# Three mixing and feed-forward layers with linear, sparse, memory and delta-rule attention

A Trainium2 kernel in Tile, and a series of changes to it. Each change is traced through the code, then its result is given.

The kernel keeps the activations in eight SBUF tiles `self.x` and passes them through phases `a` to `cf`, each with its own SBUF pool and its own PSUM pool of tagged buffers. Weights arrive by DMA through the rotating tags `raw`, `whi` and `wlo`, and each projection sums three matmuls over high and low parts in PSUM. In phase `a`, `merge` advances the generator `gla` beside `fill_a`, and `on` gives `fill_a` the tags `f` and `mm` in place of `s` and `aux`. TensorE writes PSUM, while VectorE, ScalarE and GpSimd do the elementwise work and the copies. No semaphore is written by hand: the order follows from the data dependencies and from the slots of each tag.

## The inputs

The reference program's inputs, by name, type and shape:

~~~text
x: float32 [1, 512, 1024]
mem: float32 [1, 256, 1024]
g_mix: float32 [2, 1024]
g_ffn: float32 [2, 1024]
g_mem: float32 [2, 1024]
w_mem_kv: float32 [2, 1024, 1024]
w_up: float32 [2, 1024, 5632]
conv_w: float32 [2, 3, 2816]
conv_b: float32 [2, 2816]
w_down: float32 [2, 2816, 1024]
a_w_in: float32 [1, 1024, 2064]
a_w_alpha: float32 [1, 16, 256]
a_b_alpha: float32 [1, 256]
a_g_head: float32 [1, 128]
a_w_out: float32 [1, 1024, 1024]
g_kv: float32 [1024]
w_kv: float32 [1024, 768]
pe_k: float32 [32, 64]
pe_v: float32 [32, 64]
w_ck1: float32 [2048, 256]
w_ck2: float32 [256, 64]
w_cv1: float32 [2048, 256]
w_cv2: float32 [256, 64]
b_w_in: float32 [1, 1024, 1048]
b_w_out: float32 [1, 1024, 1024]
g_final: float32 [1024]
w_norm_mix_2: float32 [1, 1024]
w_mix_in_2: float32 [1, 1024, 3592]
w_sconv_2: float32 [1, 3, 256]
w_gdn_conv_2: float32 [1, 4, 1536]
gdn_a_log_2: float32 [1, 4]
gdn_dt_bias_2: float32 [1, 4]
w_gdn_norm_2: float32 [1, 128]
w_mix_out_2: float32 [1, 1024, 1024]
w_norm_ffn_2: float32 [1, 1024]
w_ffn_up_2: float32 [1, 1024, 5632]
w_ffn_conv_2: float32 [1, 3, 5632]
w_ffn_down_2: float32 [1, 2816, 1024]
w_norm_final_2: float32 [1024]
~~~

## The kernel

This version passes the check below. Parts that the changes do not touch are left out, as marked.

~~~python
import math
from contextlib import contextmanager
import numpy as np
import concourse.bacc as bacc
import concourse.bass as bass
import concourse.tile as tile
from concourse import mybir
from concourse.bass_utils import run_bass_kernel_spmd
F32 = mybir.dt.float32
F32R = mybir.dt.float32r
AF = mybir.ActivationFunctionType
ALU = mybir.AluOpType
AX = mybir.AxisListType
PSUM = bass.MemoryType.PSUM
P = 128
T = 512
D = 1024
KC = 8
FF = 2816
NJ = FF // P
EPS = 1e-6
CHUNKS = ((0, 6), (6, 12), (12, 17), (17, 22))
NEG = -1.0e30
def unit_list():
    u = []
    full = tuple(range(KC))
    def f(key, src, l, cols):
        u.append((key, src, l, full, cols, P))
    def t(key, src, l, cols):
        u.append((key + (0,), src, l, (0, 1, 2, 3), cols, len(cols)))
        u.append((key + (1,), src, l, (4, 5, 6, 7), cols, len(cols)))
# ... lines 32 to 83 left out
def unit_map():
    m, off = {}, 0
    for key, src, l, kcs, cols, width in unit_list():
        m[key] = (off, len(kcs), width)
        off += P * len(kcs) * width
    return m, off
VEC = (("gmix", 16), ("gffn", 16), ("gmem", 16), ("gkv", 8), ("gfin", 8), ("wn2", 8), ("wf2", 8),
       ("wfin2", 8), ("cw", 132), ("cb", 44), ("fc2", 132), ("sconv", 6), ("gconv", 48),
       ("ghead", 1), ("gdnn", 1), ("pek", 16), ("pev", 16), ("alog", 16), ("dtb", 16))
CST = (("ident", 128), ("masks", 1024), ("tri", 128), ("strict", 128), ("nlow", 128),
       ("nones", 128), ("negm", 128))
CPH = (("mlev", 1152), ("alibi", 512), ("cdist", 128), ("qsc", 4))
SMALL = (("walpha", 256), ("wck2", 128), ("wcv2", 128))
def offsets(spec):
    m, o = {}, 0
    for n, w in spec:
        m[n] = (o, w)
        o += w
    return m, o
# ... lines 103 to 137 left out
def layout(inp):
# ... lines 139 to 149 left out
    rep = lambda a: np.broadcast_to(np.tile(np.asarray(a, np.float32).reshape(-1), 4)[None, :], (P, 16))
# ... lines 151 to 170 left out
class Net:
    def __init__(self, tc, ins, out):
        self.tc, self.nc, self.ins, self.out = tc, tc.nc, ins, out
        nc = self.nc
        self.V, self.A, self.G, self.PE = nc.vector, nc.scalar, nc.gpsimd, nc.tensor
        self.umap = unit_map()[0]
        self.voff, self.nv = offsets(VEC)
        self.coff, self.ncst = offsets(CST)
        self.n = 0
        self.flip = 0
        pool = lambda name, bufs, **k: tc.tile_pool(name=name, bufs=bufs, **k)
        self.pools = (pool("keep", 1), pool("wpool", 3), pool("xr", 16), pool("tiny", 4))
        self.stag, self.ptag = "s", "aux"
    def __enter__(self):
        self.keep, self.wpool, self.xr, self.tiny = [p.__enter__() for p in self.pools]
        return self
    def __exit__(self, *a):
        for p in reversed(self.pools):
            p.__exit__(*a)
    @contextmanager
    def phase(self, name, sbuf, psum):
        self.sbufs, self.pbufs = sbuf, psum
        with self.tc.tile_pool(name=name + "_s", bufs=1, reuse_waits="tile") as self.scr, \
                self.tc.tile_pool(name=name + "_p", bufs=1, space=PSUM, reuse_waits="tile") as self.ps:
            yield
    @contextmanager
    def stream(self, stag, ptag):
        old = self.stag, self.ptag
        self.stag, self.ptag = stag, ptag
        yield
        self.stag, self.ptag = old
    def on(self, stag, ptag, gen):
        it = iter(gen)
        while True:
            with self.stream(stag, ptag):
                try:
                    next(it)
                except StopIteration as e:
                    return e.value
            yield
    def name(self, s):
        self.n += 1
        return f"{s}{self.n}"
    def s(self, shape=(P, T), tag=None, bufs=None):
        tag = tag or self.stag
        return self.scr.tile(list(shape), F32, tag=tag, name=self.name(tag), bufs=bufs or self.sbufs[tag])
    def r(self, shape=(P, T), tag=None, bufs=None):
        return self.s(shape, tag, bufs).bitcast(F32R)
    def xsplit(self, src, gain):
        h = self.xr.tile([P, T], F32R, tag="xr", name=self.name("xh"))
        l = self.xr.tile([P, T], F32R, tag="xr", name=self.name("xl"))
        return self.split(src, gain, pair=(h, l))
    def t(self, shape, tag="t", bufs=None):
        tag = self.stag + tag
        return self.tiny.tile(list(shape), F32, tag=tag, name=self.name(tag), bufs=bufs)
    def p(self, shape=(P, T), tag=None):
        tag = tag or self.ptag
        return self.ps.tile(list(shape), F32, tag=tag, name=self.name(tag), bufs=self.pbufs[tag])
    def mm(self):
        return self.p(tag="mm")
    def v(self, name, i=0, n=1):
        o = self.voff[name][0] + i
        return self.vec[:, o:o + n]
    def c(self, name):
        o, w = self.coff[name]
        return self.cst[:, o:o + w]
    def phase_const(self, name):
        o, w = offsets(CPH)[0][name]
        t = self.s((P, w), "c_" + name, 1)
        self.nc.sync.dma_start(out=t, in_=self.ins["cph"][:, o:o + w])
        return t
    def setup(self):
        nc, sync = self.nc, self.nc.sync
        self.x = [self.keep.tile([P, T], F32, name=f"x{k}") for k in range(KC)]
        self.vec = self.keep.tile([P, self.nv], F32, name="vec")
        self.small = self.keep.tile([P, 512], F32, name="small")
        self.cst = self.keep.tile([P, self.ncst], F32, name="cst")
        sync.dma_start(out=self.vec, in_=self.ins["vec"])
        for k in range(KC):
            (sync if k % 2 else nc.scalar).dma_start(out=self.x[k], in_=self.ins["xT"][k])
        self.A.dma_start(out=self.cst, in_=self.ins["cst"])
        self.A.dma_start(out=self.small, in_=self.ins["small"])
        self.ident = self.c("ident")
        self.masks = self.c("masks").rearrange("p (l t) -> p l t", l=8)
        self.ones = self.keep.tile([P, 1], F32, name="ones")
        self.G.memset(self.ones, 1.0)
    def weights(self, *key):
        off, nk, width = self.umap[key]
        n = nk * width
        raw = self.wpool.tile([P, 1024], F32, tag="raw", name=self.name("raw"), bufs=4)
        hi = self.wpool.tile([P, 1024], F32R, tag="whi", name=self.name("whi"), bufs=3)
        lo = self.wpool.tile([P, 1024], F32R, tag="wlo", name=self.name("wlo"), bufs=3)
        self.nc.sync.dma_start(out=raw[:, :n], in_=self.ins["wp"][off:off + P * n].rearrange("(p n) -> p n", p=P))
        self.A.activation(out=hi[:, :n], in_=raw[:, :n], func=AF.Copy)
        self.V.tensor_tensor(out=lo[:, :n], in0=raw[:, :n], in1=hi[:, :n].bitcast(F32), op=ALU.subtract)
        view = lambda t: t[:, :n].rearrange("p (k w) -> p k w", k=nk)
        return view(hi), view(lo)
    def acc3(self, out, wh, wl, xh, xl, first, last):
        mm = self.PE.matmul
        mm(out=out, lhsT=wh, rhs=xh, start=first, stop=False)
        mm(out=out, lhsT=wh, rhs=xl, start=False, stop=False)
        mm(out=out, lhsT=wl, rhs=xh, start=False, stop=last)
    def proj(self, key, xs, n=T):
        wh, wl = self.weights(*key)
        ps = self.mm()
        nk = wh.shape[1]
        for k in range(nk):
            self.acc3(ps[:, :n], wh[:, k], wl[:, k], xs[k][0], xs[k][1], k == 0, k == nk - 1)
        return ps
    def proj_tok(self, key, xs, nt):
        ps = [self.p((P, 2, 256), tag="mm") for _ in range(nt // 2)]
        for half in range(2):
            wh, wl = self.weights(*key, half)
            for k in range(4):
                xh, xl = xs[4 * half + k]
                first, last = half == 0 and k == 0, half == 1 and k == 3
                for t in range(nt):
                    sl = slice(t * P, (t + 1) * P)
                    o = ps[t // 2][:, t % 2]
                    fst = first and t % 2 == 0
                    mm = self.PE.matmul
                    mm(out=o, lhsT=xh[:, sl], rhs=wh[:, k], start=fst, stop=False, skip_group_check=True)
                    mm(out=o, lhsT=xh[:, sl], rhs=wl[:, k], start=False, stop=False, skip_group_check=True)
                    mm(out=o, lhsT=xl[:, sl], rhs=wh[:, k], start=False, stop=last, skip_group_check=True)
        return ps
    def split(self, src, gain=None, n=T, lo_eng=None, pair=None):
        h, l = pair or (self.r()[:, :n], self.r()[:, :n])
        if gain is None:
            self.A.activation(out=h, in_=src, func=AF.Copy)
            (lo_eng or self.V).tensor_tensor(out=l, in0=src, in1=h.bitcast(F32), op=ALU.subtract)
        else:
            self.A.activation(out=h, in_=src, func=AF.Copy, scale=gain)
            self.V.scalar_tensor_tensor(out=l, in0=src, scalar=gain, in1=h.bitcast(F32), op0=ALU.mult,
                                        op1=ALU.subtract)
        return h, l
    def table(self):
        self.tc.keep_in_program_order(self.nc.scalar.preload_act_table_set("natural_log_exp_and_others"))
    def sigmoid(self, out, src):
        self.A.activation(out=out, in_=src, func=AF.Abs)
        self.A.activation(out=out, in_=out, func=AF.Exp, scale=-1.0)
        self.A.activation(out=out, in_=out, func=AF.Ln, bias=1.0)
        self.V.scalar_tensor_tensor(out=out, in0=src, scalar=0.0, in1=out, op0=ALU.min, op1=ALU.subtract)
        self.A.activation(out=out, in_=out, func=AF.Exp)
    def silu(self, x, eng=None):
        g = self.s(x.shape)
        self.sigmoid(g, x)
        (eng or self.V).tensor_tensor(out=x, in0=x, in1=g, op=ALU.mult)
    def rsqrt(self, src, shape, scale, eps):
        v, y, w = self.t(shape, "rs_v"), self.t(shape, "rs_y"), self.t(shape, "rs_w")
        self.V.tensor_scalar(out=v, in0=src, scalar1=scale, scalar2=eps, op0=ALU.mult, op1=ALU.add)
        self.A.activation(out=w, in_=v, func=AF.Ln)
        self.A.activation(out=y, in_=w, func=AF.Exp, scale=-0.5)
        self.V.tensor_tensor(out=w, in0=y, in1=y, op=ALU.mult)
        self.V.tensor_tensor(out=w, in0=w, in1=v, op=ALU.mult)
        self.V.tensor_scalar(out=w, in0=w, scalar1=-0.5, scalar2=1.5, op0=ALU.mult, op1=ALU.add)
        o = self.t(shape, "rs_o", bufs=8)
        self.V.tensor_tensor(out=o, in0=y, in1=w, op=ALU.mult)
        return o
    def bcast(self, cols, ps=None):
        ps = self.p() if ps is None else ps
        for t, c in enumerate(cols):
            self.PE.transpose(ps[:, t * P:(t + 1) * P], c.to_broadcast([P, P]), self.ident)
        return ps
# ... lines 334 to 347 left out
    def col_sum(self, acc, n=T):
        ps = self.p()
        for t in range(n // P):
            self.PE.matmul(out=ps[:, t:t + 1], lhsT=acc[:, t * P:(t + 1) * P], rhs=self.ones, start=True, stop=True)
        return ps[:, :n // P]
    def rstd(self, acc, n=T):
        return self.rsqrt(self.col_sum(acc, n), [P, n // P], 1.0 / D, EPS)
    def spread(self, rs, n=T):
        ps = self.bcast([rs[:, t:t + 1] for t in range(n // P)])
        R = self.s()[:, :n]
        self.V.tensor_copy(R, ps[:, :n])
        return R
    def row_rstd(self, sqs, scale, eps):
        n = len(sqs)
        ps = self.p()
        for i, q in enumerate(sqs):
            for t in range(4):
                self.PE.matmul(out=ps[:, t * n + i:t * n + i + 1], lhsT=q[:, t * P:(t + 1) * P], rhs=self.ones,
                               start=True, stop=True)
        return self.rsqrt(ps[:, :4 * n], [P, 4 * n], scale, eps)
    def stack(self, src, g, n=T):
        a, b = slice(64 * g, 64 * g + 64), slice(64 - 64 * g, 128 - 64 * g)
        o = self.r()[:, :n]
        self.A.activation(out=o[a], in_=src[a], func=AF.Copy)
        self.V.tensor_tensor(out=o[b], in0=src[a], in1=o[a].bitcast(F32), op=ALU.subtract)
        return o
    def twice(self, src, g, h, l):
        a, b = slice(64 * g, 64 * g + 64), slice(64 - 64 * g, 128 - 64 * g)
        self.A.activation(out=h[a], in_=src[a], func=AF.Copy)
        self.V.tensor_tensor(out=l[a], in0=src[a], in1=h[a].bitcast(F32), op=ALU.subtract)
        self.A.activation(out=h[b], in_=src[a], func=AF.Copy)
        self.V.tensor_copy(l[b], l[a].bitcast(F32))
    def mem_kv(self, l):
        M = 256
        xs = []
        acc = None
        for k in range(0, KC, 2):
# ... lines 385 to 395 left out
            for i in range(2):
                g = self.v("gmem", 8 * l + k + i)
                x = m[:, i]
                self.A.activation(out=h[:, i], in_=x, func=AF.Copy, scale=g)
                self.V.scalar_tensor_tensor(out=lo[:, i], in0=x, scalar=g, in1=h[:, i].bitcast(F32), op0=ALU.mult,
                                            op1=ALU.subtract)
                xs.append((h[:, i], lo[:, i]))
        if l == 0:
            self.G.tensor_tensor(out=acc[:, :M], in0=acc[:, :M], in1=acc[:, M:], op=ALU.add)
            self.mem_rs = self.keep.tile([P, 2], F32, name="mem_rs")
            self.V.tensor_copy(self.mem_rs, self.rstd(acc, M))
            self.mem_R = self.keep.tile([P, M], F32, name="mem_R")
# ... lines 408 to 416 left out
        for i in range(2):
            ps, = self.proj_tok(("mv", l, i), xs, 2)
            for t in range(2):
                self.A.activation(out=mv[t][:, i * M:(i + 1) * M], in_=ps[:, t], func=AF.Copy,
                                  scale=self.mem_rs[:, t:t + 1])
            yield
        return mk, mv
    def mem_head(self, h, q, mk, mv):
        M = 256
        kT = mk[h // 2][:, h % 2]
        pt = [self.s(), self.s()]
        for half in range(2):
# ... lines 429 to 446 left out
            for m in range(2):
                self.V.tensor_copy(pt[m][:, half * M:(half + 1) * M], pp[:, m])
        po = self.p()
        for m in range(2):
            self.PE.matmul(out=po, lhsT=mv[m][:, h * P:(h + 1) * P], rhs=pt[m], start=m == 0, stop=m == 1)
        return self.split(po)
    def mem_attend(self, l, name, xs, R):
        mk, mv = yield from self.mem_kv(l)
        out = []
        for h in range(4):
            ps = self.proj((name, h), xs)
            q = self.s()
            self.V.scalar_tensor_tensor(out=q, in0=ps, scalar=P ** -0.5, in1=R, op0=ALU.mult, op1=ALU.mult)
            yield
            out.append(self.mem_head(h, q, mk, mv))
            yield
        return out
    def gla(self, xs, R, rs):
        V, A, G, PE = self.V, self.A, self.G, self.PE
# ... lines 466 to 474 left out
            V.scalar_tensor_tensor(out=q[i], in0=ps, scalar=0.125, in1=R, op0=ALU.mult, op1=ALU.mult)
            ps = self.proj(("gk", i), xs)
            k.append(self.s())
            V.tensor_tensor(out=k[i], in0=ps, in1=R, op=ALU.mult)
        la = []
        wal = self.small[:17, 0:256]
        for half in range(2):
            ps = self.p((P, 2, 256))
            for i in range(2):
                t = 2 * half + i
                PE.matmul(out=ps[:, i], lhsT=alr[:17, t * P:(t + 1) * P], rhs=wal, start=True, stop=True)
            e = self.s((P, 2, 256))
            A.activation(out=e, in_=ps, func=AF.Abs)
            A.activation(out=e, in_=e, func=AF.Exp, scale=-1.0)
            A.activation(out=e, in_=e, func=AF.Ln, bias=1.0)
            V.scalar_tensor_tensor(out=e, in0=ps, scalar=0.0, in1=e, op0=ALU.min, op1=ALU.subtract)
            h, lo = self.r((P, 2, 256)), self.r((P, 2, 256))
            A.activation(out=h, in_=e, func=AF.Copy)
            V.tensor_tensor(out=lo, in0=e, in1=h.bitcast(F32), op=ALU.subtract)
            la += [(h[:, i], lo[:, i]) for i in range(2)]
        ml = self.s((P, 9, P), "E").rearrange("p l t -> p (l t)")
        o, w = offsets(CPH)[0]["mlev"]
        self.nc.sync.dma_start(out=ml, in_=self.ins["cph"][:, o:o + w])
        mlev = self.scr.tile([P, 1152], F32R, tag="mlev", name="mlev", bufs=1)
        V.tensor_copy(mlev, ml)
        v = [self.s() for _ in range(4)]
        for i in range(2):
            pss = self.proj_tok(("gv", i), xs, 4)
            for t in range(4):
                A.activation(out=v[t][:, i * 256:(i + 1) * 256], in_=pss[t // 2][:, t % 2], func=AF.Copy,
                             scale=rs[:, t:t + 1])
        yield
        S = [None, None]
        out = self.s((P, 4, T), "go")
        for t in range(4):
            tok = slice(t * P, (t + 1) * P)
            po = [self.p((P, 2, P), "acc") for _ in range(2)]
            Es, els = [], []
            for p in range(2):
                E = self.s((P, 9, P), "E")
                el = self.t([P, 1], "el")
                for g in range(3):
                    ps = self.p((P, 3, P))
                    rhs = mlev[:, g * 384:(g + 1) * 384]
                    sl = slice(p * P, (p + 1) * P)
                    PE.matmul(out=ps, lhsT=la[t][0][:, sl], rhs=rhs, start=True, stop=False)
                    PE.matmul(out=ps, lhsT=la[t][1][:, sl], rhs=rhs, start=False, stop=True)
                    A.activation(out=E[:, 3 * g:3 * g + 3], in_=ps, func=AF.Exp)
                V.tensor_copy(el, E[:, 7, P - 1:])
                for l in range(7):
                    h = 64 >> l
                    f = lambda ap: ap.rearrange("p (b u h) -> p b u h", u=2, h=h)
                    e = f(E[:, l])
                    V.tensor_tensor(out=e[:, :, 1], in0=e[:, :, 1], in1=f(q[p][:, tok])[:, :, 1], op=ALU.mult)
                    G.tensor_tensor(out=e[:, :, 0], in0=e[:, :, 0], in1=f(k[p][:, tok])[:, :, 0], op=ALU.mult)
                V.tensor_tensor(out=E[:, 7], in0=E[:, 7], in1=q[p][:, tok], op=ALU.mult)
                V.tensor_tensor(out=E[:, 8], in0=E[:, 8], in1=k[p][:, tok], op=ALU.mult)
                Es.append(E)
                els.append(el)
                yield
            for hd in range(4):
                p, hh = divmod(hd, 2)
                E = Es[p]
                rows = slice(64 * hh, 64 * hh + 64)
                am = self.s((P, 8, P), "am")
                for g in range(2):
                    ps = self.p((P, 4, P))
                    for l in range(4):
                        lv = 4 * g + l
                        a, b = (E[rows, lv],) * 2 if lv < 7 else (k[p][rows, tok], q[p][rows, tok])
                        PE.matmul(out=ps[:, l], lhsT=a, rhs=b, start=True, stop=True)
                    V.tensor_tensor(out=am[:, 4 * g:4 * g + 4], in0=ps, in1=self.masks[:, 4 * g:4 * g + 4], op=ALU.mult)
                at = self.s((P, P), "at")
                V.tensor_reduce(out=at, in_=am.rearrange("p l t -> p t l"), axis=AX.X, op=ALU.add)
                o = po[hh][:, p]
                PE.matmul(out=o, lhsT=v[t][:, hd * P:(hd + 1) * P], rhs=at, start=True, stop=t == 0)
                if t:
                    PE.matmul(out=o, lhsT=S[p][rows], rhs=E[rows, 7], start=False, stop=True)
                if hh == 0 or t == 3:
                    continue
                pk = self.p((P, P))
                PE.transpose(pk, E[:, 8], ident)
                kt = self.s((P, P), "kt")
                A.activation(out=kt, in_=pk, func=AF.Copy)
                pS = self.p((P, P))
                for i in range(2):
                    PE.matmul(out=pS[64 * i:64 * i + 64], lhsT=kt[:, 64 * i:64 * i + 64],
                              rhs=v[t][:, (2 * p + i) * P:(2 * p + i + 1) * P], start=True, stop=True)
                Sn = self.s((P, P), "S")
                if t == 0:
                    V.tensor_copy(Sn, pS)
                else:
                    V.scalar_tensor_tensor(out=Sn, in0=S[p], scalar=els[p], in1=pS, op0=ALU.mult, op1=ALU.add)
                S[p] = Sn
                yield
            for hh in range(2):
                A.activation(out=out[:, hh::2, tok], in_=po[hh], func=AF.Copy)
        sqs = []
        for h in range(4):
            sq = self.s()
            A.activation(out=sq, in_=out[:, h], func=AF.Square)
            sqs.append(sq)
        rs = self.row_rstd(sqs, 1.0 / P, EPS)
        return [out[:, h] for h in range(4)], [[rs[:, 4 * t + h:4 * t + h + 1] for t in range(4)] for h in range(4)]
    def gated_norm(self, outs, cols, gain, gates):
        cat = []
        for h in range(4):
            pb = self.bcast(cols[h])
            o = outs[h]
            self.V.scalar_tensor_tensor(out=o, in0=o, scalar=gain, in1=pb, op0=ALU.mult, op1=ALU.mult)
            self.V.tensor_tensor(out=o, in0=o, in1=gates[h], op=ALU.mult)
            cat.append(self.split(o, lo_eng=self.G))
        return cat
    def silu_gates(self, name, xs, R):
        out = []
        for i in range(4):
            ps = self.proj((name, i), xs)
            z = self.s()
            self.V.tensor_tensor(out=z, in0=ps, in1=R, op=ALU.mult)
            self.silu(z, self.G)
            out.append(z)
            yield
        return out
    def fill_a(self, xs, R):
        m = yield from self.mem_attend(0, "amq", xs, R)
        yield from self.add_proj("ao", 0, m)
        return (yield from self.silu_gates("gr", xs, R))
    def fill_b(self, xs, R):
        m = yield from self.mem_attend(1, "bmq", xs, R)
        yield from self.add_proj("bo", 0, m)
    def merge(self, *gens, rates=None):
        out, live = [None] * len(gens), list(range(len(gens)))
        while live:
            for i in list(live):
                for _ in range(rates[i] if rates else 1):
                    try:
                        next(gens[i])
                    except StopIteration as e:
                        out[i] = e.value
                        live.remove(i)
                        break
        return out
    def add_proj(self, name, part, cat, done=None):
        for u in range(4):
            wh, wl = self.weights(name, part, u)
            for i in range(2):
                o = 2 * u + i
                ps = self.mm()
                c = slice(i * P, (i + 1) * P)
                for k in range(4):
                    self.acc3(ps, wh[:, k, c], wl[:, k, c], cat[k][0], cat[k][1], k == 0, k == 3)
                self.V.tensor_tensor(out=self.x[o], in0=self.x[o], in1=ps, op=ALU.add)
                if done is not None:
                    done(o)
            yield
    def conv(self, src, taps, width, bias=None, out=None):
        V = self.V
        o = self.s() if out is None else out
        if bias is None:
            V.tensor_scalar(out=o, in0=src[:, 0:T], scalar1=taps(0), scalar2=None, op0=ALU.mult)
        else:
            V.tensor_scalar(out=o, in0=src[:, 0:T], scalar1=taps(0), scalar2=bias, op0=ALU.mult, op1=ALU.add)
        for j in range(1, width):
            V.scalar_tensor_tensor(out=o, in0=src[:, j:j + T], scalar=taps(j), in1=o, op0=ALU.mult, op1=ALU.add)
        return o
    def padded(self, ps, R, width):
        w = width - 1
        t = self.s((P, 520), "pad")
        self.G.memset(t[:, 0:w], 0.0)
        self.V.tensor_tensor(out=t[:, w:w + T], in0=ps, in1=R, op=ALU.mult)
        return t[:, :w + T]
    def ffn(self, b, xs, R, done):
        V, A, G = self.V, self.A, self.G
# ... lines 648 to 664 left out
        def down(ci, gs):
            for o in range(KC):
                ps = self.proj(("dn", b, ci, o), gs)
                V.tensor_tensor(out=self.x[o], in0=self.x[o], in1=ps, op=ALU.add)
                if ci == len(CHUNKS) - 1:
                    done(o)
# ... lines 671 to 678 left out
    def feeder(self, gains, square=True, sq_scale=None):
        st = {"xs": [[] for _ in gains], "acc": None}
        def done(o):
            for i, g in enumerate(gains):
                st["xs"][i].append(self.xsplit(self.x[o], g(o)))
            if not square:
                return
            sq = self.s()
            if sq_scale is None:
                self.A.activation(out=sq, in_=self.x[o], func=AF.Square)
            else:
                self.A.activation(out=sq, in_=self.x[o], func=AF.Square, scale=sq_scale(o))
            if st["acc"] is None:
                st["acc"] = sq
            else:
                self.G.tensor_tensor(out=st["acc"], in0=st["acc"], in1=sq, op=ALU.add)
        return st, done
    def compress(self, kv):
        V, A, PE = self.V, self.A, self.PE
        flat = []
        for src, pe in zip(kv, ("pek", "pev")):
            F = [self.s((P, 8, 64)) for _ in range(2)]
# ... lines 701 to 711 left out
        for u in range(4):
            w = []
            for i in range(2):
                w.append(self.wpool.tile([P, 4, 256], F32, tag="raw", name=self.name("raw"), bufs=4))
# ... lines 716 to 740 left out
    def nsa(self, xs, R, rs):
        V, A, G, PE = self.V, self.A, self.G, self.PE
# ... lines 743 to 763 left out
        VSW = self.s((P, 4, 256), "VSW")
        pss = self.proj_tok(("vsw",), xkv, 4)
        for t in range(4):
            A.activation(out=VSW[:, t], in_=pss[t // 2][:, t % 2], func=AF.Copy, scale=rs[:, t:t + 1])
        yield
        hk, hv = self.compress(kv)
# ... lines 770 to 782 left out
        VC = self.s((64, 64), "VC", 1)
# ... lines 784 to 789 left out
        for t in range(4):
            PE.transpose(pg[:, t], glr[:24, t * P:(t + 1) * P], ident[:24, :24])
        gates = self.s((P, 4, 8, 3), "gates", 1)
        gflat = gates.rearrange("p t h b -> p (t h b)")
        self.sigmoid(gflat, pg.rearrange("p t h -> p (t h)"))
        yield
        def scores(j, Q, qt):
            n = P * (qt + 1)
            tok = slice(qt * P, qt * P + P)
            mx, sm, gs = [self.t([P, 2, 3], x) for x in ("nmx", "nsm", "ngs")]
            ec = self.s((P, 2, 32), "ec", 3)
            es = []
            if qt == 3:
                pc = self.p((P, 2, 32), "S")
                for hh in range(2):
                    PE.matmul(out=pc[:, hh], lhsT=Q[hh][:, tok], rhs=KSh[hh][:, :32], start=True, stop=False)
                    PE.matmul(out=pc[:, hh], lhsT=Q[hh][:, tok], rhs=KSl[hh][:, :32], start=False, stop=True)
            for hh in range(2):
                q = Q[hh][:, tok]
                o = 32 if qt < 3 else 0
                ps = self.p(tag="S")
# ... lines 811 to 829 left out
            V.reciprocal(out=sm, in_=sm)
            V.tensor_tensor(out=gs, in0=sm, in1=gates[:, qt, j::4], op=ALU.mult)
            for hh in range(2):
                for br in range(3):
                    G.tensor_scalar(out=es[hh][br], in0=es[hh][br], scalar1=gs[:, hh, br:br + 1], scalar2=1.0,
                                    op0=ALU.mult, op1=ALU.mult)
            return ec, es
        def values(qt, ec, es, po):
            tok = slice(qt * P, qt * P + P)
            pt = self.p((64, P), "tp")
            PE.transpose(pt, ec.rearrange("p h n -> p (h n)"), ident)
# ... lines 841 to 850 left out
            for hh in range(2):
                r32 = slice(32 * hh, 32 * hh + 32)
                PE.matmul(out=po[64 * hh:64 * hh + 64, tok], lhsT=VC[r32], rhs=ct[r32], start=True, stop=False)
            for br in range(2):
                for st in range(qt + 1):
                    for hh in range(2):
                        c = br * P + 64 * hh
                        PE.matmul(out=po[64 * hh:64 * hh + 64, tok], lhsT=VSW[:, st, c:c + 64],
                                  rhs=pT[2 * br + hh][:, st], start=False, stop=br == 1 and st == qt)
        cat = []
        held = None
        for j in range(4):
# ... lines 863 to 865 left out
            Q = [self.stack(t, hh) for hh in range(2)]
            po = self.p(tag="acc")
            for qt in range(4):
                new = (qt,) + scores(j, Q, qt) + (po,)
                if held is not None:
                    values(*held)
# ... lines 872 to 894 left out
    def stick(self, xs, R, rs):
        V, A, G, PE = self.V, self.A, self.G, self.PE
        low = self.keep.tile([P, 2, P], F32R, name="low")
# ... lines 898 to 902 left out
        for t in range(4):
            A.activation(out=sv[t], in_=pss[t // 2][:, t % 2], func=AF.Copy, scale=rs[:, t:t + 1])
        yield
        cat = []
        for i in range(2):
# ... lines 908 to 913 left out
            yield
            po = self.p(tag="sacc")
            for hh in range(2):
                rows = slice(64 * hh, 64 * hh + 64)
# ... lines 918 to 937 left out
                for j in range(4):
# ... lines 939 to 948 left out
                    G.tensor_tensor(out=z[:, :P], in0=z[:, :P], in1=strict, op=ALU.mult)
                    hd = 2 * i + hh
                    PE.matmul(out=po[rows, P * j:], lhsT=sv[j][:, 64 * hd:64 * hd + 64], rhs=z, start=j == 0,
                              stop=j == 3)
                    yield
            cat.append(self.split(po))
            yield
        return cat
    def gdn_gates(self, xs, R):
        V, A, PE = self.V, self.A, self.PE
# ... lines 959 to 964 left out
        k = lambda n: self.keep.tile([P, 16], F32, name=n)
# ... lines 966 to 989 left out
    def gdn_head(self, h, xs, R, gt):
        V, A, G, PE = self.V, self.A, self.G, self.PE
# ... lines 992 to 1005 left out
        for a in (q, k):
            s = self.s()
            A.activation(out=s, in_=a, func=AF.Square)
            sq.append(s)
        rs = self.row_rstd(sq, 1.0, EPS)
        yield
        pb = self.bcast([rs[:, 2 * t:2 * t + 1] for t in range(4)])
        V.scalar_tensor_tensor(out=q, in0=q, scalar=P ** -0.5, in1=pb, op0=ALU.mult, op1=ALU.mult)
        pb = self.bcast([rs[:, 2 * t + 1:2 * t + 2] for t in range(4)])
        V.tensor_tensor(out=k, in0=k, in1=pb, op=ALU.mult)
        pb = self.bcast([col(beta, c) for c in range(4)])
# ... lines 1017 to 1028 left out
        U, AT = hf(), self.s()
# ... lines 1030 to 1038 left out
        W = hf()
# ... lines 1040 to 1042 left out
        yield
        tok = []
        rest = self.gdn_rest(k, v, q, eg, DT, AT, tok)
        for l in range(5, -1, -1):
            Ul, M, Pt = hf(), hf(), hf()
            for i in range(2):
                G.tensor_tensor(out=c2(Ul[i]), in0=c2(U[i]), in1=mask(l), op=ALU.mult)
                pm = self.p((P, 256))
                two(lambda s: PE.transpose(pm[:, s], W[i][:, s], ident))
                A.activation(out=M[i], in_=pm, func=AF.Copy)
            next(rest, None)
            yield
            for i in range(2):
                pp = self.p((P, 256))
                two(lambda s: PE.matmul(out=pp[:, s], lhsT=Ul[i][:, s], rhs=M[i][:, s], start=True, stop=True))
                A.activation(out=Pt[i], in_=pp, func=AF.Copy)
            yield
            for i in range(2):
# ... lines 1061 to 1063 left out
            yield
        kt, vt = tok
        Wb, wT = hf(), hf()
        row = lambda a, i: a[:, h::4][:, 2 * i:2 * i + 2].unsqueeze(2).to_broadcast([P, 2, P])
        for i in range(2):
            V.tensor_tensor(out=c2(Wb[i]), in0=c2(W[i]), in1=row(beta, i), op=ALU.mult)
            G.tensor_tensor(out=c2(W[i]), in0=c2(W[i]), in1=row(beG, i), op=ALU.mult)
            pw = self.p((P, 256))
            two(lambda s: PE.matmul(out=pw[:, s], lhsT=kt[:, 256 * i + s.start:256 * i + s.stop], rhs=W[i][:, s],
                                    start=True, stop=True))
            A.activation(out=wT[i], in_=pw, func=AF.Copy, scale=-1.0)
        yield
        S = None
        po = self.p(tag="acc")
        for c in range(4):
            s = slice(c * P, c * P + P)
# ... lines 1080 to 1086 left out
            if c < 3:
                vs = self.s((P, P), "vn")
                A.activation(out=vs, in_=pn, func=AF.Copy, scale=col(tail, c))
            yield
            if c < 3:
                pS = self.p((P, P))
                PE.matmul(out=pS, lhsT=kt[:, s], rhs=vs, start=True, stop=True)
                Sn = self.s((P, P), "S")
                if S is None:
                    V.tensor_copy(Sn, pS)
                else:
                    V.scalar_tensor_tensor(out=Sn, in0=S, scalar=col(tot, c), in1=pS, op0=ALU.mult, op1=ALU.add)
            PE.matmul(out=po[:, s], lhsT=vn, rhs=AT[:, s], start=True, stop=S is None)
            if S is not None:
                PE.matmul(out=po[:, s], lhsT=S, rhs=eg[:, s], start=False, stop=True)
            S = Sn
            yield
        o, sq = self.s(), self.s()
        A.activation(out=sq, in_=po, func=AF.Square)
        V.tensor_copy(o, po)
        rs = self.row_rstd([sq], 1.0 / P, EPS)
        return o, [rs[:, t:t + 1] for t in range(4)]
    def gdn_rest(self, k, v, q, eg, DT, AT, out):
        four = lambda f: [f(slice(c * P, c * P + P)) for c in range(4)]
        ps = self.p()
        four(lambda sl: self.PE.matmul(out=ps[:, sl], lhsT=k[:, sl], rhs=q[:, sl], start=True, stop=True))
        self.V.tensor_tensor(out=AT, in0=ps, in1=DT, op=ALU.mult)
        self.G.tensor_tensor(out=eg, in0=eg, in1=q, op=ALU.mult)
        yield
        for a in (k, v):
            ps = self.p()
            four(lambda sl: self.PE.transpose(ps[:, sl], a[:, sl], self.ident))
            out.append(self.s())
            self.A.activation(out=out[-1], in_=ps, func=AF.Copy)
            yield
    def heads(self, xs, R, gt, lag):
        gens = [self.gdn_head(h, xs, R, gt) for h in range(4)]
        out, tick, live = [None] * 4, 0, set(range(4))
        while live:
            for h in range(4):
                if h in live and tick >= lag[h]:
                    try:
                        next(gens[h])
                    except StopIteration as e:
                        out[h] = e.value
                        live.discard(h)
            tick += 1
            yield
        return out
    def fill_c(self, xs, R, rs):
        a = yield from self.stick(xs, R, rs)
        b = yield from self.short_conv(xs, R)
        yield from self.add_proj("mo", 0, b + a)
        return (yield from self.silu_gates("dz", xs, R))
    def run(self):
        V = self.V
        seq = lambda g: self.merge(g)[0]
        with self.phase("a", {"s": 18, "f": 14, "E": 3, "am": 2, "go": 1, "at": 2, "kt": 2, "S": 4}, {"mm": 3, "aux": 3, "acc": 2}):
            self.setup()
            self.table()
            st, done = self.feeder([lambda o: self.v("gmix", o)])
            for o in range(KC):
                done(o)
            xs = st["xs"][0]
            rs = self.rstd(st["acc"])
            R = self.spread(rs)
            (outs, cols), gates = self.merge(self.gla(xs, R, rs), self.on("f", "mm", self.fill_a(xs, R)), rates=(1, 3))
            cat = self.gated_norm(outs, cols, self.v("ghead"), gates)
            st, done = self.feeder([lambda o: self.v("gffn", o)])
            seq(self.add_proj("ao", 1, cat, done))
            rs = self.rstd(st["acc"])
        ffn = {"s": 44, "pad": 4}, {"mm": 6, "aux": 2}
        with self.phase("af", *ffn):
            R = self.spread(rs)
            xs = st["xs"][0]
            st, done = self.feeder([lambda o: self.v("gmix", 8 + o)])
            self.ffn(0, xs, R, done)
            self.table()
            rs = self.rstd(st["acc"])
        with self.phase("b", {"s": 28, "f": 13, "KS": 4, "VSW": 1, "hT": 3},
                        {"mm": 2, "S": 2, "tp": 2, "acc": 1, "aux": 1}):
            R = self.spread(rs)
            xs = st["xs"][0]
            ocat, _ = self.merge(self.nsa(xs, R, rs), self.on("f", "mm", self.fill_b(xs, R)), rates=(2, 3))
            st, done = self.feeder([lambda o: self.v("gffn", 8 + o)])
            seq(self.add_proj("bo", 1, ocat, done))
            rs = self.rstd(st["acc"])
        with self.phase("bf", *ffn):
            R = self.spread(rs)
            gw = self.t([P, 8], "gw", 1)
            V.tensor_tensor(out=gw, in0=self.v("gfin", 0, 8), in1=self.v("wn2", 0, 8), op=ALU.mult)
            xs = st["xs"][0]
            st, done0 = self.feeder([lambda o: gw[:, o:o + 1]])
            st2, done1 = self.feeder([], sq_scale=lambda o: self.v("gfin", o))
            def both(o):
                done0(o)
                done1(o)
            self.ffn(1, xs, R, both)
            self.table()
            r1 = self.rstd(st["acc"])
            t1, t2 = self.t([P, 4], "fin", 2), self.t([P, 4], "fin", 2)
            V.tensor_tensor(out=t1, in0=r1, in1=r1, op=ALU.mult)
            ss = self.col_sum(st2["acc"])
# ... lines 1190 to 1195 left out
        with self.phase("c", sb, {"mm": 3, "aux": 3, "acc": 1, "sacc": 1}):
            R1 = self.spread(r1)
            R = self.spread(t2)
# ... lines 1199 to 1202 left out
            gt = self.gdn_gates(xs, R)
            heads, gates = self.merge(self.heads(xs, R, gt, (0, 10, 20, 30)),
                                      self.on("f", "mm", self.fill_c(xs, R, t2)), rates=(1, 1))
            gcat = self.gated_norm([a[0] for a in heads], [a[1] for a in heads], self.v("gdnn"), gates)
            st, done = self.feeder([lambda o: self.v("wf2", o)])
            seq(self.add_proj("mo", 1, gcat, done))
            rs = self.rstd(st["acc"])
        with self.phase("cf", *ffn):
            R = self.spread(rs)
# ... lines 1212 to 1215 left out
            R = self.spread(self.rstd(st["acc"]))
# ... lines 1217 to 1221 left out
def body(tc, ins, out):
    with Net(tc, ins, out) as net:
        net.run()
def kernel(**inputs):
    arrays = layout(inputs)
    nc = bacc.Bacc("TRN2", target_bir_lowering=False, num_devices=1)
    ins = {n: nc.dram_tensor(n, a.shape, mybir.dt.from_np(a.dtype), kind="ExternalInput").ap()
           for n, a in arrays.items()}
    out = nc.dram_tensor("yT", (KC, P, T), F32, kind="ExternalOutput").ap()
    with tile.TileContext(nc) as tc:
        body(tc, ins, out)
    r = run_bass_kernel_spmd(nc, [arrays], core_ids=[0])
    return np.ascontiguousarray(np.asarray(r.results[0]["yT"]).reshape(D, T).T)[None]
~~~

## The check

Each version is built for the chip and then run in the instruction-level simulator with its race detector on. The run must end, and the outputs must be finite and agree with the reference within bounds. A version can fail by a data race (a PSUM bank conflict among them), a semaphore race, a deadlock, NaN or inf, wrong values, a read of memory that it has not written, or a refusal by the build. The simulator fills memory that was never written with NaN and refuses most reads of bytes that still belong to an earlier tile. Tile gives a tile its slot at its first write; tiles of one tag take their slots in the order in which the code first writes them, while other ready work may be reordered; a deadlock over slots is found when the kernel is built.

## Change 1, to the kernel above

~~~diff
--- before.py
+++ after.py
@@ -508,7 +508,7 @@
         out = self.s((P, 4, T), "go")
         for t in range(4):
             tok = slice(t * P, (t + 1) * P)
-            po = [self.p((P, 2, P), "acc") for _ in range(2)]
+            po = self.p((P, 4, P), "acc")
             Es, els = [], []
             for p in range(2):
                 E = self.s((P, 9, P), "E")
@@ -546,7 +546,7 @@
                     V.tensor_tensor(out=am[:, 4 * g:4 * g + 4], in0=ps, in1=self.masks[:, 4 * g:4 * g + 4], op=ALU.mult)
                 at = self.s((P, P), "at")
                 V.tensor_reduce(out=at, in_=am.rearrange("p l t -> p t l"), axis=AX.X, op=ALU.add)
-                o = po[hh][:, p]
+                o = po[:, hd]
                 PE.matmul(out=o, lhsT=v[t][:, hd * P:(hd + 1) * P], rhs=at, start=True, stop=t == 0)
                 if t:
                     PE.matmul(out=o, lhsT=S[p][rows], rhs=E[rows, 7], start=False, stop=True)
@@ -567,8 +567,7 @@
                     V.scalar_tensor_tensor(out=Sn, in0=S[p], scalar=els[p], in1=pS, op0=ALU.mult, op1=ALU.add)
                 S[p] = Sn
                 yield
-            for hh in range(2):
-                A.activation(out=out[:, hh::2, tok], in_=po[hh], func=AF.Copy)
+            A.activation(out=out[:, :, tok], in_=po, func=AF.Copy)
         sqs = []
         for h in range(4):
             sq = self.s()
@@ -1150,7 +1149,7 @@
             xs = st["xs"][0]
             rs = self.rstd(st["acc"])
             R = self.spread(rs)
-            (outs, cols), gates = self.merge(self.gla(xs, R, rs), self.on("f", "mm", self.fill_a(xs, R)), rates=(1, 3))
+            (outs, cols), gates = self.merge(self.gla(xs, R, rs), self.on("f", "mm", self.fill_a(xs, R)), rates=(1, 2))
             cat = self.gated_norm(outs, cols, self.v("ghead"), gates)
             st, done = self.feeder([lambda o: self.v("gffn", o)])
             seq(self.add_proj("ao", 1, cat, done))
~~~

The change replaces the two `acc` tiles per token block in `gla` with one four-head tile `po`, copies it out in one activation, and lowers the `fill_a` rate in `merge` from 3 to 2. Two things are to be checked: whether no head's `start=True` matmul falls between another head's two matmuls in `po`'s bank, and whether the new interleaving leaves every slot wait satisfiable.

For each `hd` the loop issues the matmul with `rhs=at, start=True, stop=t == 0` and then, under `if t:`, the `S[p][rows]` matmul into the same `o`. Four heads of 128 fp32 columns fill one 2 KiB bank. A `start=True` clears bits and no data, and head `hd + 1`'s follows head `hd`'s second matmul, so every sum stays whole. The slots hold too: at the printed `yield` lines of `fill_a` no `mm` tile is unread, and one `acc` tile per block fits two slots.

`rows` is `slice(64 * hh, 64 * hh + 64)`. For `t` above 0, head 0's `S[p][rows]` matmul uses array rows 0 to 63 and head 1's uses rows 64 to 127, and both write all 128 partitions of `po`'s bank. The Trainium skill, "PSUM — Partial Sum Buffer", leaves synchronizing different row tiles in one bank to software. Between the two, PE waits for head 1's `at`, which depends on head 1's mask matmuls into `ps`. Those need nothing from `po` and can be ready before head 0's `at` is reduced. No wait covers head 0's write, so the two writes race.

Verdict: it fails with a data race.

Result: the version failed with a data race.

~~~text
PsumBankConflict: PSUM bank conflict (core 0): PE WRITE(acc203_1189) and the earlier PE WRITE(acc203_1189) both use PSUM bank 7, partitions 0-31, and nothing orders them: the earlier instruction is PE instruction #646 and engine PE is only synchronized with PE instructions through #643. PSUM collision: two Tensor Engine matmuls from different row tiles (stationary operands at SBUF partitions 0 and 64, tiling mode 64x128) write the same PSUM bank quadrant (partitions 0-127 and 0-127) without ordering. The PE array runs different row tiles of one tiling mode concurrently; on trn2 this is NRT error 1004 (PSUM_COLLISION) at 4 or more fp32 columns per matmul and silently wrong sums at 1-2 columns. Order the two with a semaphore wait, or put them on different banks. (neuron-cc's scheduler fences such pairs, in a pass concourse does not run; Tile serializes the accesses to each PSUM bank.)
[cut]
~~~

## Change 2, to the kernel above

~~~diff
--- before.py
+++ after.py
@@ -1150,7 +1150,7 @@
             xs = st["xs"][0]
             rs = self.rstd(st["acc"])
             R = self.spread(rs)
-            (outs, cols), gates = self.merge(self.gla(xs, R, rs), self.on("f", "mm", self.fill_a(xs, R)), rates=(1, 3))
+            (outs, cols), gates = self.merge(self.gla(xs, R, rs), self.on("f", "mm", self.fill_a(xs, R)), rates=(1, 1))
             cat = self.gated_norm(outs, cols, self.v("ghead"), gates)
             st, done = self.feeder([lambda o: self.v("gffn", o)])
             seq(self.add_proj("ao", 1, cat, done))
~~~

The change lowers the rate at which `merge` advances `fill_a` beside `gla` in phase `a` from three steps per round to one. Two things are to be checked: whether every slot of the `f`, `mm` and weight tags is released by work that can run before its next first write, and whether `fill_a` has run to its end, with `gates` returned, before `gated_norm` reads them.

Inside the merge only `fill_a` runs under `self.on("f", "mm", ...)`, so the `f` tiles are written in its own order at any rate. The tags `mm`, `raw`, `whi` and `wlo` are shared with `gla`. In `proj`, `proj_tok` and `add_proj` no `yield` stands between `self.weights(...)` and the matmuls that read its tiles. The printed callers read each `mm` tile before they yield: into `q` in `mem_attend`, `z` in `silu_gates`, `self.x[o]` in `add_proj`. A parked generator holds no shared slot, and the largest printed set live at once, the pair of `proj_tok(("gv", i), xs, 4)`, fits three slots. Every such wait is on readers earlier in the code. `R` keeps its `s` slot while `fill_a` still reads it, but behind its first printed `yield` `gla` takes untagged `s` tiles for `sqs` alone, and the last readers of `k`, `la` and `v` stand earlier.

`gla` has 15 printed yields (1 + 8 + 6) and `fill_a` at least 18 (2 + 8 + 4 + 4). `while live:` drops a generator only at its `StopIteration`, so the other is advanced to its own end. `on` returns `e.value` and `merge` stores it, so `gates` holds four `z` tiles before `gated_norm` is called, and no later printed line of the phase takes an `f` tile.

Verdict: it passes the check.

Result: the version passed the check.

## Change 3, on top of change 2

~~~diff
--- before.py
+++ after.py
@@ -508,7 +508,7 @@
         out = self.s((P, 4, T), "go")
         for t in range(4):
             tok = slice(t * P, (t + 1) * P)
-            po = [self.p((P, 2, P), "acc") for _ in range(2)]
+            po = self.p((P, 4, P), "acc")
             Es, els = [], []
             for p in range(2):
                 E = self.s((P, 9, P), "E")
@@ -546,7 +546,7 @@
                     V.tensor_tensor(out=am[:, 4 * g:4 * g + 4], in0=ps, in1=self.masks[:, 4 * g:4 * g + 4], op=ALU.mult)
                 at = self.s((P, P), "at")
                 V.tensor_reduce(out=at, in_=am.rearrange("p l t -> p t l"), axis=AX.X, op=ALU.add)
-                o = po[hh][:, p]
+                o = po[:, hd]
                 PE.matmul(out=o, lhsT=v[t][:, hd * P:(hd + 1) * P], rhs=at, start=True, stop=t == 0)
                 if t:
                     PE.matmul(out=o, lhsT=S[p][rows], rhs=E[rows, 7], start=False, stop=True)
@@ -567,8 +567,7 @@
                     V.scalar_tensor_tensor(out=Sn, in0=S[p], scalar=els[p], in1=pS, op0=ALU.mult, op1=ALU.add)
                 S[p] = Sn
                 yield
-            for hh in range(2):
-                A.activation(out=out[:, hh::2, tok], in_=po[hh], func=AF.Copy)
+            A.activation(out=out[:, :, tok], in_=po, func=AF.Copy)
         sqs = []
         for h in range(4):
             sq = self.s()
@@ -1150,7 +1149,7 @@
             xs = st["xs"][0]
             rs = self.rstd(st["acc"])
             R = self.spread(rs)
-            (outs, cols), gates = self.merge(self.gla(xs, R, rs), self.on("f", "mm", self.fill_a(xs, R)), rates=(1, 1))
+            (outs, cols), gates = self.merge(self.gla(xs, R, rs), self.on("f", "mm", self.fill_a(xs, R)), rates=(2, 3))
             cat = self.gated_norm(outs, cols, self.v("ghead"), gates)
             st, done = self.feeder([lambda o: self.v("gffn", o)])
             seq(self.add_proj("ao", 1, cat, done))
~~~

The change gives `gla` one four-head `acc` tile `po` per token block, copied out in one activation, and sets the `merge` rates to two steps of `gla` and three of `fill_a`. Two things are to be checked: whether each head's two matmuls complete before another head's `start=True` clears `po`'s bank, and whether the new step order lets every tag's slots be freed in time.

`po` is `(P, 4, P)` in fp32, 2 KiB per partition, so its four heads share one bank. Per head the code issues the `at` matmul with `start=True` and, for `t` above 0, the `S[p][rows]` matmul directly after it into the same columns. The next head's `start=True` comes behind both and clears only bits, so no partial sum is overwritten. On slots, `acc` is written by `gla` alone, one tile per block in two slots, and the printed `fill_a` steps end with their `mm` tiles read. Two steps beside three change neither fact.

What remains is how the two accumulating matmuls meet. With `rows = slice(64 * hh, 64 * hh + 64)`, head 0 contracts over partitions from 0 and head 1 over partitions from 64. The Trainium skill, "TensorE: Matmul & The Clock Gate", says that matmuls in distinct row groups run concurrently. Both write 128 partitions of this bank. The full-height `at` matmul between them waits on VectorE's `at`, hence on head 1's mask matmuls, which do not depend on head 0's `S[p][rows]` matmul and may precede it. That wait proves nothing about head 0's write, and the bank takes two unordered writes.

Verdict: it fails with a data race.

Result: the version failed with a data race.

~~~text
PsumBankConflict: PSUM bank conflict (core 0): PE WRITE(acc258_1419) and the earlier PE WRITE(acc258_1419) both use PSUM bank 6, partitions 0-31, and nothing orders them: the earlier instruction is PE instruction #774 and engine PE is only synchronized with PE instructions through #772. PSUM collision: two Tensor Engine matmuls from different row tiles (stationary operands at SBUF partitions 0 and 64, tiling mode 64x128) write the same PSUM bank quadrant (partitions 0-127 and 0-127) without ordering. The PE array runs different row tiles of one tiling mode concurrently; on trn2 this is NRT error 1004 (PSUM_COLLISION) at 4 or more fp32 columns per matmul and silently wrong sums at 1-2 columns. Order the two with a semaphore wait, or put them on different banks. (neuron-cc's scheduler fences such pairs, in a pass concourse does not run; Tile serializes the accesses to each PSUM bank.)
[cut]
~~~

## Change 4, to the kernel above

~~~diff
--- before.py
+++ after.py
@@ -1141,7 +1141,7 @@
     def run(self):
         V = self.V
         seq = lambda g: self.merge(g)[0]
-        with self.phase("a", {"s": 18, "f": 14, "E": 3, "am": 2, "go": 1, "at": 2, "kt": 2, "S": 4}, {"mm": 3, "aux": 3, "acc": 2}):
+        with self.phase("a", {"s": 18, "f": 14, "E": 3, "am": 2, "go": 1, "at": 2, "kt": 2, "S": 4}, {"mm": 2, "aux": 3, "acc": 3}):
             self.setup()
             self.table()
             st, done = self.feeder([lambda o: self.v("gmix", o)])
~~~

The change moves one PSUM buffer in phase `a` from tag `mm` to tag `acc`, making them two and three. Two things are to be checked: whether `proj_tok`, `mem_head` and the rest of `fill_a` never need more than two `mm` tiles live at once, and whether `gla`'s pairs of `po` tiles rotate through three `acc` slots with each slot read out before its reuse.

`proj_tok(("gv", i), xs, 4)` takes `nt // 2` = 2 `mm` tiles, sums both over its two halves, and the four activations into `v[t]` read them before the next `i`. In `fill_a`, `proj_tok(("mv", l, i), xs, 2)` takes one tile, and `proj` in `mem_attend` and `silu_gates` takes one that the next lines read. `add_proj` adds each `ps` to `self.x[o]` before it takes another. `mem_head` runs in phase `b` too, through `fill_b` under `on("f", "mm", ...)`, where `mm` is already 2. Two slots carry every printed use.

Each block `t` takes two `acc` tiles, and the activations into `out[:, hh::2, tok]` read both at the block's end, ahead of the next block's matmuls in the code. So the next pair finds the third slot free and one more released by those copies, and no slot waits on a later reader. Within one `po[hh]` tile all accumulating matmuls use the same `rows`, and the next tile in its bank waits for the copy that read it. The counts 2 + 3 + 3 fill the eight banks exactly, since each tile takes one bank.

Verdict: it passes the check.

Result: the version passed the check.

## Change 5, on top of change 4

~~~diff
--- before.py
+++ after.py
@@ -1150,7 +1150,7 @@
             xs = st["xs"][0]
             rs = self.rstd(st["acc"])
             R = self.spread(rs)
-            (outs, cols), gates = self.merge(self.gla(xs, R, rs), self.on("f", "mm", self.fill_a(xs, R)), rates=(1, 3))
+            (outs, cols), gates = self.merge(self.gla(xs, R, rs), self.on("f", "mm", self.fill_a(xs, R)), rates=(1, 2))
             cat = self.gated_norm(outs, cols, self.v("ghead"), gates)
             st, done = self.feeder([lambda o: self.v("gffn", o)])
             seq(self.add_proj("ao", 1, cat, done))
~~~

The change lowers the rate at which `merge` advances `fill_a` beside `gla` from 3 to 2, with `mm` at two buffers and `acc` at three. Two things are to be checked: whether the two `mm` slots serve all of `fill_a`'s tiles in the new first-write order without a circular wait, and whether each step of `fill_a` takes its untagged tiles under its own `f` and `mm` tags.

The printed `mm` uses of `gla`, its `proj` calls and `proj_tok(("gv", i), xs, 4)`, stand before its first printed `yield`. Behind it the printed PSUM tiles are `aux` and `acc`. The `gv` pair needs both slots, and activations into `v[t]` read it with no `yield` between. In `fill_a` each `mm` tile of `mem_attend`, `add_proj` and `silu_gates` is read in the step that wrote it. So when a tile is first written, the tile two places before it in `mm` has all its readers earlier in the code. That holds for two steps per round as for any other number, and no wait closes a circle.

`on` runs each `next(it)` inside `with self.stream(stag, ptag):`, and its own `yield` stands outside that block. During a step `s()` resolves to `f`, `p()` to `mm`, and `t()` prefixes its tag with `f`. Before `merge` resumes `gla`, `stream` has restored `s` and `aux`. Calls inside `yield from`, such as `self.split(po)` and `self.silu(z, self.G)`, run in the same step and take the same tags.

Verdict: it passes the check.

Result: the version passed the check.

## Change 6, on top of change 2

~~~diff
--- before.py
+++ after.py
@@ -508,7 +508,7 @@
         out = self.s((P, 4, T), "go")
         for t in range(4):
             tok = slice(t * P, (t + 1) * P)
-            po = [self.p((P, 2, P), "acc") for _ in range(2)]
+            po = self.p((P, 4, P), "acc")
             Es, els = [], []
             for p in range(2):
                 E = self.s((P, 9, P), "E")
@@ -546,7 +546,7 @@
                     V.tensor_tensor(out=am[:, 4 * g:4 * g + 4], in0=ps, in1=self.masks[:, 4 * g:4 * g + 4], op=ALU.mult)
                 at = self.s((P, P), "at")
                 V.tensor_reduce(out=at, in_=am.rearrange("p l t -> p t l"), axis=AX.X, op=ALU.add)
-                o = po[hh][:, p]
+                o = po[:, hd]
                 PE.matmul(out=o, lhsT=v[t][:, hd * P:(hd + 1) * P], rhs=at, start=True, stop=t == 0)
                 if t:
                     PE.matmul(out=o, lhsT=S[p][rows], rhs=E[rows, 7], start=False, stop=True)
@@ -567,8 +567,7 @@
                     V.scalar_tensor_tensor(out=Sn, in0=S[p], scalar=els[p], in1=pS, op0=ALU.mult, op1=ALU.add)
                 S[p] = Sn
                 yield
-            for hh in range(2):
-                A.activation(out=out[:, hh::2, tok], in_=po[hh], func=AF.Copy)
+            A.activation(out=out[:, :, tok], in_=po, func=AF.Copy)
         sqs = []
         for h in range(4):
             sq = self.s()
~~~

The change holds all four heads of a token block in one `acc` tile `po` in `gla` and copies them to `out` in one activation, at rates of one step each. Two things are to be checked: whether each head's accumulating `S[p]` matmul finds its `has_written` bits still set by its own first matmul, and whether `po[:, hd]` lands in `out` at head `hd`.

Head `hd`'s first matmul has `start=True`: it clears the bits of the whole bank and sets those of its own 128 columns. For `t` above 0 the next write to `po` in the code is the same head's `S[p][rows]` matmul, and head `hd + 1`'s `start=True` comes after it. The bits are therefore still set, and the product is added. For the copy, `out[:, :, tok]` and `po` are both `(P, 4, P)`, so `po[:, hd]` lands at head `hd`.

The fault lies in which array rows write this bank. `S[p][rows]` starts at partition 0 for `hh` 0 and at 64 for `hh` 1, and for `t` above 0 heads 0 and 1 both write all four quadrants of one bank. The Trainium skill, "PSUM — Partial Sum Buffer", lists two row tiles of one tiling mode writing one bank and quadrant as a collision unless software orders them. Both matmuls sit on PE. The wait between them is for head 1's `at`, reached through `am` and head 1's mask matmuls, which read `E`, `k` and `q` and can be issued before head 0's `S[p][rows]` matmul. No wait between the two covers head 0's matmul, so the writes are unordered for the race detector.

Verdict: it fails with a data race.

Result: the version failed with a data race.

~~~text
PsumBankConflict: PSUM bank conflict (core 0): PE WRITE(acc162_948) and the earlier PE WRITE(acc162_948) both use PSUM bank 7, partitions 0-31, and nothing orders them: the earlier instruction is PE instruction #614 and engine PE is only synchronized with PE instructions through #608. PSUM collision: two Tensor Engine matmuls from different row tiles (stationary operands at SBUF partitions 0 and 64, tiling mode 64x128) write the same PSUM bank quadrant (partitions 0-127 and 0-127) without ordering. The PE array runs different row tiles of one tiling mode concurrently; on trn2 this is NRT error 1004 (PSUM_COLLISION) at 4 or more fp32 columns per matmul and silently wrong sums at 1-2 columns. Order the two with a semaphore wait, or put them on different banks. (neuron-cc's scheduler fences such pairs, in a pass concourse does not run; Tile serializes the accesses to each PSUM bank.)
[cut]
~~~
